# A change to a kernel

A Trainium2 kernel in Tile. Each change is traced through the code before it is run; then its result is given, and at the end why.

## The inputs

From the reference program:

~~~python
D_MODEL = 1024
BATCH = 1
SEQ = 1024
DEPTH = 1
N_HEADS_A = 4
HEAD_QK = 64
HEAD_V = 2 * HEAD_QK
ATTN_WIDTH = N_HEADS_A * HEAD_V
Q_BLOCK = 128
CONV_WIDTH = 512
CONV_KERNEL = 31
Q_COLS = N_HEADS_A * 2 * HEAD_QK
K_COLS = N_HEADS_A * 2 * HEAD_QK
V_COLS = ATTN_WIDTH
GLU_COLS = 2 * CONV_WIDTH
GATE_COLS = 2 * D_MODEL
IN_COLS = Q_COLS + K_COLS + V_COLS + GLU_COLS + GATE_COLS
D_FF = ((8 * D_MODEL + 3 * 256 - 1) // (3 * 256)) * 256
N_BUCKETS = 32
MAX_EXACT = 16
MAX_DISTANCE = 128
EPS = 1e-6
NEG_INF = -1e30
kernel_name = 'hybrid_diffattn_conformer_adaln_block'
_first_inputs = setup_inputs
_narrow_inputs = setup_inputs
~~~

The reference program's inputs, by name, type and shape:

~~~text
x: float32 [1, 1024, 1024]
c: float32 [1, 1024]
w_ada: float32 [1, 1024, 6144]
b_ada: float32 [1, 6144]
norm1_g: float32 [1, 1024]
norm2_g: float32 [1, 1024]
final_g: float32 [1024]
w_in: float32 [1, 1024, 4608]
lambda_q1: float32 [1, 64]
lambda_k1: float32 [1, 64]
lambda_q2: float32 [1, 64]
lambda_k2: float32 [1, 64]
rel_bias: float32 [32, 4]
attn_sub_g: float32 [1, 128]
w_o_attn: float32 [1, 512, 1024]
conv_w: float32 [1, 31, 512]
conv_b: float32 [1, 512]
conv_ln_g: float32 [1, 512]
conv_ln_b: float32 [1, 512]
w_o_conv: float32 [1, 512, 1024]
b_o_conv: float32 [1, 1024]
w_out: float32 [1, 1024, 1024]
w_ffn_in: float32 [1, 1024, 5632]
w_ffn_out: float32 [1, 2816, 1024]
~~~

## The kernel

This version passes the check below.

~~~python
import math
from contextlib import ExitStack
import concourse.bass as bass
import concourse.tile as tile
from concourse import mybir
from concourse.masks import make_identity
from concourse._compat import with_exitstack
F32 = mybir.dt.float32
F32R = mybir.dt.float32r
AF = mybir.ActivationFunctionType
ALU = mybir.AluOpType
AX = mybir.AxisListType
P = 128
S = 1024
D = 1024
KD = D // P
H = 4
DQ = 64
CONV = 31
NCV = 4
DFF = 2816
NFF = DFF // P
EPS = 1e-6
LAM_INIT = 0.8 - 0.6 * math.exp(0.0)
N_BUCKETS = 32
HB = 512
NSLOT = 32
NXS = 8
NCA = 0
AO = 1
AA = 4
AG = 0
CVB = 512
A_MAX = 2.0 ** 64 * (1.0 - 2.0 ** -24)
SQ_MAX = 2.0 ** 118 * (1.0 - 2.0 ** -20)
O_BADA = 0
O_N1G = 48
O_N2G = 56
O_FG = 64
O_CB = 72
O_LNG = 76
O_LNB = 80
O_BOC = 84
O_SUBG = 92
O_C = 93
O_CW = 101
N_VEC = O_CW + NCV * CONV
@with_exitstack
def tile_hybrid_block(ctx: ExitStack, tc: tile.TileContext, xT, vecs, lamv, relb, bsel, bmask, jrev,
                      w_ada, w_v, w_in, w_oa, w_oc, w_out, w_fi, w_fo, outT):
    nc = tc.nc
    V, A, T, G = nc.vector, nc.scalar, nc.tensor, nc.gpsimd
    const = ctx.enter_context(tc.tile_pool(name="const", bufs=1))
    wp = ctx.enter_context(tc.tile_pool(name="wp", bufs=2))
    tp = ctx.enter_context(tc.tile_pool(name="tp", bufs=4))
    sp = ctx.enter_context(tc.tile_pool(name="sp", bufs=NSLOT))
    dp = ctx.enter_context(tc.tile_pool(name="dp", bufs=1, space=bass.MemoryType.DRAM))
    def slot(name, dt=F32):
        return sp.tile([P, S], dt, tag="s4", name=name)
    def t2(name, dt=F32):
        return tp.tile([P, HB], dt, tag="t2", name=name)
    def hf_sl(hf):
        return slice(hf * HB, (hf + 1) * HB)
    def split_hi(dst, src, scale=1.0):
        return A.activation(dst, src, AF.Copy, scale=scale)
    def split(hi, lo, src):
        split_hi(hi, src)
        V.tensor_tensor(out=lo, in0=src, in1=hi.bitcast(F32), op=ALU.subtract)
    def load_w(src, n, name):
        raw = wp.tile([P, D], F32, tag="wraw", name=f"wr_{name}")
        hi = wp.tile([P, D], F32R, tag="whi", name=f"wh_{name}")
        lo = wp.tile([P, D], F32R, tag="wlo", name=f"wl_{name}")
        nc.sync.dma_start(raw[:, :n], src)
        split(hi[:, :n], lo[:, :n], raw[:, :n])
        return hi, lo
    def mm3(out, sh, sl, mh, ml, start, stop):
        T.matmul(out, sh, mh, start=start, stop=False)
        T.matmul(out, sh, ml, start=False, stop=False)
        T.matmul(out, sl, mh, start=False, stop=stop)
    def gemm_half(ps, w, acts, hf):
        n = len(acts)
        for k, (ah, al) in enumerate(acts):
            ks = slice(k * P, (k + 1) * P)
            mm3(ps, w[0][:, ks], w[1][:, ks], ah[:, hf_sl(hf)], al[:, hf_sl(hf)], k == 0, k == n - 1)
    def rstd_from(ps, n, scale):
        r = t2("rstd")
        A.activation(r[:, :n], ps[:, :n], AF.Ln, bias=eps, scale=scale)
        A.activation(r[:, :n], r[:, :n], AF.Exp, scale=-0.5)
        return r
    def ada_accum(eng, acc, chunk):
        eng.tensor_scalar(out=acc, in0=chunk(0), scalar1=cact[:, 0:1], scalar2=None, op0=ALU.mult)
        for k in range(1, KD):
            eng.scalar_tensor_tensor(out=acc, in0=chunk(k), scalar=cact[:, k:k + 1], in1=acc,
                                     op0=ALU.mult, op1=ALU.add)
    def col(g, k):
        return cols[:, g * KD + k:g * KD + k + 1]
    def ada_finish(g, k, ps):
        i = g * KD + k
        if g in (1, 4):
            og = (O_N1G if g == 1 else O_N2G) + k
            V.scalar_tensor_tensor(out=col(g, k), in0=ps, scalar=bada[:, i:i + 1], in1=vec[:, og:og + 1],
                                   op0=ALU.add, op1=ALU.mult)
        else:
            V.tensor_tensor(out=col(g, k), in0=ps, in1=bada[:, i:i + 1], op=ALU.add)
    ada_todo = [(g, k) for g in (2, 4, 3, 5) for k in range(KD)]
    ada_open = []
    def ada_step(bank, pool, bufs):
        if ada_open:
            g, k, acc = ada_open.pop()
            ps = bank("cps")
            T.matmul(ps[:, 0:1], acc, ones[:, 0:1], start=True, stop=True)
            ada_finish(g, k, ps[:, 0:1])
        if ada_todo:
            g, k = ada_todo.pop(0)
            ch = pool.tile([P, D], F32, tag="ada1", name="ada1", bufs=bufs)
            nc.sync.dma_start(ch, w_ada[g, k])
            acc = tp.tile([P, P], F32, tag="acc1", name="acc1", bufs=2)
            ada_accum(V, acc, lambda kk: ch[:, kk * P:(kk + 1) * P])
            ada_open.append((g, k, acc))
    def conv_fill(p):
        prio = tc.cur_priority
        tc.cur_priority = prio + 6000
        cv.append(slot(f"cv{p}"))
        cw = O_CW + p * CONV
        for a in range(0, S, CVB):
            out = cv[p]
            V.tensor_scalar(out=out[:, a:a + CVB], in0=u[p][:, a:a + CVB], scalar1=vec[:, cw + CONV - 1:cw + CONV],
                            scalar2=vec[:, O_CB + p:O_CB + p + 1], op0=ALU.mult, op1=ALU.add)
            for s in range(1, CONV):
                lo = max(a, s)
                V.scalar_tensor_tensor(out=out[:, lo:a + CVB], in0=u[p][:, lo - s:a + CVB - s],
                                       scalar=vec[:, cw + CONV - 1 - s:cw + CONV - s], in1=out[:, lo:a + CVB],
                                       op0=ALU.mult, op1=ALU.add)
        tc.cur_priority = prio
    vec = const.tile([P, N_VEC], F32, name="vec")
    nc.sync.dma_start(vec, vecs)
    ident = const.tile([P, P], F32, name="ident")
    ones = const.tile([P, P], F32, name="ones")
    G.memset(ones, 1.0)
    make_identity(nc, ident)
    eps = const.tile([P, 1], F32, name="eps")
    G.memset(eps, EPS)
    eps64 = const.tile([P, 1], F32, name="eps64")
    G.memset(eps64, EPS * 2.0 ** -64)
    heps = const.tile([P, 1], F32, name="heps")
    G.memset(heps, EPS * 2.0 ** -3)
    cact = const.tile([P, KD], F32, name="cact")
    silu_c = A.activation(cact, vec[:, O_C:O_C + KD], AF.Silu)
    def ln_exp_table(after):
        with tc.issue_after(after.ins):
            return A.preload_act_table_set("natural_log_exp_and_others")
    ln_exp_table(silu_c)
    bada = const.tile([P, 6 * KD], F32, name="bada")
    V.tensor_copy(bada, vec[:, O_BADA:O_BADA + 6 * KD])
    for g in (1, 4):
        V.tensor_scalar(out=bada[:, g * KD:(g + 1) * KD], in0=bada[:, g * KD:(g + 1) * KD], scalar1=1.0, scalar2=None,
                        op0=ALU.add)
    cols = const.tile([P, 6 * KD], F32, name="cols")
    hhi = [slot(f"hhi{k}", F32R) for k in range(KD)]
    hlo = [slot(f"hlo{k}", F32R) for k in range(KD)]
    hacts = list(zip(hhi, hlo))
    vf = []
    aT = []
    u = []
    cv = []
    with tc.tile_pool(name="psS", bufs=2, space=bass.MemoryType.PSUM) as psS, \
            tc.tile_pool(name="psG", bufs=2, space=bass.MemoryType.PSUM) as psG, \
            tc.tile_pool(name="psT", bufs=2, space=bass.MemoryType.PSUM) as psT:
        def bankT(name):
            return psT.tile([P, HB], F32, tag="T", name=name)
        def bankG(name):
            return psG.tile([P, HB], F32, tag="G", name=name)
        def rms_stat(get):
            ps = bankT("stat")
            for k in range(KD):
                sq = t2("sq")
                A.activation(sq, get(k), AF.Square)
                T.matmul(ps, ones, sq, start=(k == 0), stop=(k == KD - 1))
            return rstd_from(ps, HB, 1.0 / D)
        def make_h(k, hf, xf, rstd, eng):
            hs = hf_sl(hf)
            eng.tensor_tensor(out=xf, in0=xf, in1=rstd, op=ALU.mult)
            A.activation(xf, xf, AF.Identity, bias=col(0, k), scale=col(1, k))
            split(hhi[k][:, hs], hlo[k][:, hs], xf)
        def qk_tiles(h):
            return ([slot(f"qp{h}{j}", F32R) for j in range(2)], [slot(f"kd{h}{j}", F32R) for j in range(2)],
                    slot(f"kl{h}", F32R))
        def rows(j):
            return slice(j * DQ, (j + 1) * DQ)
        def evac_q(ps, qk, hf):
            hs = hf_sl(hf)
            for j in range(2):
                q = qk[0][j]
                split_hi(q[rows(j), hs], ps[rows(j)], -0.125)
                V.scalar_tensor_tensor(out=q[rows(1 - j), hs], in0=ps[rows(j)], scalar=-0.125,
                                       in1=q.bitcast(F32)[rows(j), hs], op0=ALU.mult, op1=ALU.subtract)
        def evac_k(ps, qk, hf):
            hs = hf_sl(hf)
            for j in range(2):
                kd = qk[1][j]
                split_hi(kd[rows(j), hs], ps[rows(j)])
                split_hi(kd[rows(1 - j), hs], ps[rows(j)])
                V.tensor_tensor(out=qk[2][rows(j), hs], in0=ps[rows(j)], in1=kd.bitcast(F32)[rows(j), hs],
                                op=ALU.subtract)
        def evac_v(ps, t):
            for h in range(H):
                split_hi(vf[h][:, t * P:(t + 1) * P], ps[:, h * P:(h + 1) * P])
        with tc.tile_pool(name="st", bufs=2) as st:
            def xtile(k, hf):
                t = st.tile([P, HB], F32, tag="xs", name=f"xs{k}", bufs=8)
                nc.sync.dma_start(t, xT[k][:, hf_sl(hf)])
                return t
            def ada_load():
                ch = st.tile([P, 2, D], F32, tag="ada", name="adac", bufs=3)
                k = len(adas)
                for g in range(2):
                    nc.sync.dma_start(ch[:, g, :], w_ada[g, k])
                adas.append(ch)
            def wv_load():
                k = len(wvh)
                wl = slot(f"wvl{k}", F32R)
                wh = slot(f"wvh{k}", F32R)
                wr = wp.tile([P, D], F32, tag="wraw", name="wvr")
                nc.sync.dma_start(wr.rearrange("p (a n) -> p a n", a=2), w_v[k:k + 2].rearrange("a p n -> p a n"))
                split(wh, wl, wr)
                wvh.extend([wh[:, 0:HB], wh[:, HB:S]])
                wvl.extend([wl[:, 0:HB], wl[:, HB:S]])
            warm = bankT("warm")
            for _ in range(20):
                T.matmul(warm[:, 0:P], ones, ones, start=True, stop=True)
            adas, wvh, wvl = [], [], []
            ada_load()
            xs = [xtile(k, 0) for k in range(KD)]
            wv_load()
            ada_load()
            ada_load()
            qk = qk_tiles(0)
            rstd0 = rms_stat(lambda k: xs[k])
            xs1 = []
            wqk = []
            for k in range(KD):
                ch = adas[k]
                acc = st.tile([P, 2, P], F32, tag="acc", name="acc")
                ada_accum(V, acc, lambda kk: ch[:, :, kk * P:(kk + 1) * P])
                cps = bankT("cps")
                for g in range(2):
                    T.matmul(cps[:, g:g + 1], acc[:, g, :], ones[:, 0:1], start=True, stop=True)
                for g in range(2):
                    ada_finish(g, k, cps[:, g:g + 1])
                make_h(k, 0, xs[k], rstd0, G)
                if k == 0:
                    vps = [psS.tile([P, S], F32, tag="S", name="vacc") for _ in range(2)]
                    wqk = [load_w(w_in[j * H], D, f"qk0{j}") for j in range(2)]
                    gps = [bankG("g0q"), bankG("g0k")]
                ks = slice(k * P, (k + 1) * P)
                for t in range(4):
                    tcs = slice(t * P, (t + 1) * P)
                    mm3(vps[t // 2][:, hf_sl(t % 2)], hhi[k][:, tcs], hlo[k][:, tcs], wvh[k], wvl[k],
                        k == 0, k == KD - 1)
                for j, w in enumerate(wqk):
                    mm3(gps[j], w[0][:, ks], w[1][:, ks], hhi[k][:, 0:HB], hlo[k][:, 0:HB], k == 0, k == KD - 1)
                if k % 2 == 1 and k < KD - 1:
                    wv_load()
                if k + 3 < KD:
                    ada_load()
                xs1.append(xtile(k, 1))
            vf.extend(slot(f"vf{h}") for h in range(H))
            rstd1 = rms_stat(lambda k: xs1[k])
            for t in range(4):
                evac_v(vps[t // 2][:, hf_sl(t % 2)], t)
            evac_q(gps[0], qk, 0)
            evac_k(gps[1], qk, 0)
            for k in range(KD):
                make_h(k, 1, xs1[k], rstd1, V)
            gps = [bankG("g1q"), bankG("g1k")]
            vps = [psS.tile([P, S], F32, tag="S", name="vacc") for _ in range(2)]
            for k in range(KD):
                ks = slice(k * P, (k + 1) * P)
                for j, w in enumerate(wqk):
                    mm3(gps[j], w[0][:, ks], w[1][:, ks], hhi[k][:, HB:S], hlo[k][:, HB:S], k == 0, k == KD - 1)
                for t in range(4, 8):
                    tcs = slice(t * P, (t + 1) * P)
                    mm3(vps[t // 2 - 2][:, hf_sl(t % 2)], hhi[k][:, tcs], hlo[k][:, tcs], wvh[k], wvl[k],
                        k == 0, k == KD - 1)
            evac_q(gps[0], qk, 1)
            evac_k(gps[1], qk, 1)
            for t in range(4, 8):
                evac_v(vps[t // 2 - 2][:, hf_sl(t % 2)], t)
        ax = ctx.enter_context(ExitStack())
        wt = ax.enter_context(tc.tile_pool(name="wt", bufs=8))
        Bw = wt.tile([P, H, 2 * P], F32, name="Bw", tag="Bw", bufs=1)
        nlam = const.tile([P, 1], F32, name="nlam")
        g08 = const.tile([P, 1], F32, name="g08")
        lt = tp.tile([P, 4, DQ], F32, tag="lt", name="lt", bufs=1)
        nc.sync.dma_start(lt, lamv.partition_broadcast(P))
        le = tp.tile([P, 2], F32, tag="le", name="le", bufs=1)
        for j in range(2):
            V.tensor_tensor(out=lt[:, 2 * j, :], in0=lt[:, 2 * j, :], in1=lt[:, 2 * j + 1, :], op=ALU.mult)
            V.tensor_reduce(out=le[:, j:j + 1], in_=lt[:, 2 * j, :], axis=AX.X, op=ALU.add)
        A.activation(le, le, AF.Exp)
        V.tensor_tensor(out=nlam, in0=le[:, 0:1], in1=le[:, 1:2], op=ALU.subtract)
        V.tensor_scalar(out=nlam, in0=nlam, scalar1=LAM_INIT, scalar2=-1.0, op0=ALU.add, op1=ALU.mult)
        V.tensor_scalar(out=g08, in0=vec[:, O_SUBG:O_SUBG + 1], scalar1=(1.0 - LAM_INIT) * 2.0 ** -32, scalar2=None,
                        op0=ALU.mult)
        rb = tp.tile([N_BUCKETS, H], F32, tag="rb", name="rb", bufs=1)
        nc.sync.dma_start(rb, relb)
        bs = t2("bs")
        nc.sync.dma_start(bs[:N_BUCKETS, 0:384], bsel)
        bm = t2("bm")
        nc.sync.dma_start(bm[:H, 0:384], bmask)
        bps = bankT("bps")
        T.matmul(bps[:H, 0:384], rb, bs[:N_BUCKETS, 0:384], start=True, stop=True)
        V.tensor_tensor(out=bm[:H, 0:384], in0=bps[:H, 0:384], in1=bm[:H, 0:384], op=ALU.add)
        brow = dp.tile([H, 384], F32, name="brow")
        nc.sync.dma_start(brow, bm[:H, 0:384])
        jr = tp.tile([P, P], F32, tag="acc1", name="jr", bufs=2)
        nc.sync.dma_start(jr, jrev)
        for hp in range(0, H, 2):
            hk = t2("hk")
            for j in range(2):
                r0 = brow[hp + j:hp + j + 1, 0:256]
                nc.sync.dma_start(hk[:, j * 2 * P:(j + 1) * 2 * P],
                                  bass.AP(tensor=r0.tensor, offset=r0.offset, ap=[[1, P], [1, 2 * P]]))
            hps = bankT("hps")
            T.matmul(hps, jr, hk, start=True, stop=True)
            V.tensor_copy(Bw[:, hp:hp + 2, :].rearrange("p a n -> p (a n)"), hps)
        def gemm_qk(h):
            qk = qk_tiles(h)
            for j, ev in ((1, evac_k), (0, evac_q)):
                w = load_w(w_in[j * H + h], D, f"qk{h}{j}")
                for hf in range(2):
                    ps = bankG("gqk")
                    gemm_half(ps, w, hacts, hf)
                    ev(ps, qk, hf)
            return qk
        def softmax_block(h, i, qk):
            n = (i + 1) * P
            qs = slice(i * P, (i + 1) * P)
            mn = tp.tile([P, 4], F32, tag="mn", name="mn", bufs=4)
            ls = tp.tile([P, 2], F32, tag="ls", name="ls", bufs=4)
            w0 = max(0, i - 1) * P
            bw = Bw[:, h, :] if i >= 1 else Bw[:, h, P:2 * P]
            def scores(j, ps):
                q, kd, kl = qk[0][j], qk[1][j], qk[2]
                for c0 in range(0, n, HB):
                    cs = slice(c0, min(n, c0 + HB))
                    T.matmul(ps[:, cs], q[:, qs], kd[:, cs], start=True, stop=False)
                    T.matmul(ps[:, cs], q[rows(j), qs], kl[rows(j), cs], start=False, stop=True)
            def softmax(j, ps, e):
                init = mn[:, 2 + j:3 + j] if i >= 2 else 3.0e38
                V.tensor_tensor_reduce(out=ps[:, w0:n], in0=ps[:, w0:n], in1=bw, scale=1.0, scalar=init,
                                       op0=ALU.add, op1=ALU.min, accum_out=mn[:, j:j + 1])
                return A.activation(e[:, :n], ps[:, :n], AF.Exp, bias=mn[:, j:j + 1], scale=-1.0,
                                    accum_out=ls[:, j:j + 1])
            if n <= HB:
                pt = psS.tile([P, S], F32, tag="S", name="sc")
                et = wt.tile([P, S], F32, tag="e", name="e", bufs=4)
                pss = [pt[:, hf_sl(j)] for j in range(2)]
                es = [et[:, hf_sl(j)] for j in range(2)]
                for j in range(2):
                    scores(j, pss[j])
                if i >= 2:
                    V.tensor_reduce(out=mn[:, 2:4], in_=pt.rearrange("p (j n) -> p j n", j=2)[:, :, 0:w0], axis=AX.X,
                                    op=ALU.min)
                for j in range(2):
                    last = softmax(j, pss[j], es[j])
            else:
                es = []
                for j in range(2):
                    ps = psS.tile([P, S], F32, tag="S", name="sc")
                    scores(j, ps)
                    V.tensor_reduce(out=mn[:, 2 + j:3 + j], in_=ps[:, 0:w0], axis=AX.X, op=ALU.min)
                    e = wt.tile([P, S], F32, tag="e", name="e", bufs=4)
                    last = softmax(j, ps, e)
                    es.append(e)
            V.reciprocal(ls, ls)
            V.tensor_scalar(out=es[1][:, :n], in0=es[1][:, :n], scalar1=ls[:, 1:2], scalar2=nlam, op0=ALU.mult,
                            op1=ALU.mult)
            V.scalar_tensor_tensor(out=es[0][:, :n], in0=es[0][:, :n], scalar=ls[:, 0:1], in1=es[1][:, :n],
                                   op0=ALU.mult, op1=ALU.add)
            return es[0], last
        def av_pair(h, jp, ws, vh, vl):
            tiles = []
            for t in range(jp + 1):
                last = t == jp
                wps = bankT("wps")
                for kb in (2 * t, 2 * t + 1):
                    for qi in range(2):
                        if kb > 2 * jp + qi:
                            continue
                        c0 = (kb - 2 * t) * 2 * P + qi * P
                        if last and kb == 2 * jp + 1:
                            c0 = 2 * P
                        T.transpose(wps[:, c0:c0 + P], ws[qi][:, kb * P:(kb + 1) * P], ident)
                n = 3 * P if last else 4 * P
                th = wt.tile([P, HB], F32R, tag="wt", name="wth")
                tl = wt.tile([P, HB], F32R, tag="wt", name="wtl")
                split(th[:, :n], tl[:, :n], wps[:, :n])
                tiles.append((th, tl))
            av = bankT("av")
            nkb = 2 * jp + 2
            for kb in range(nkb):
                th, tl = tiles[kb // 2]
                ks = slice(kb * P, (kb + 1) * P)
                if kb == nkb - 1:
                    o, cs = av[:, P:2 * P], slice(2 * P, 3 * P)
                else:
                    o, cs = av[:, 0:2 * P], slice((kb % 2) * 2 * P, (kb % 2) * 2 * P + 2 * P)
                mm3(o, vh[:, ks], vl[:, ks], th[:, cs], tl[:, cs], kb == 0, kb == nkb - 1)
            V.tensor_scalar(out=aT[h][:, jp * 2 * P:(jp + 1) * 2 * P], in0=av[:, 0:2 * P], scalar1=A_MAX, scalar2=-A_MAX,
                            op0=ALU.min, op1=ALU.max)
        def a_norm(h, hf):
            hs = hf_sl(hf)
            af = aT[h][:, hs]
            sq = t2("asq")
            A.activation(sq, af, AF.Square, scale=2.0 ** -5)
            ps = bankT("astat")
            T.matmul(ps, ones, sq, start=True, stop=True)
            sc = 2.0 ** (10 - 7 - 64)
            r = t2("arstd")
            A.activation(r, ps, AF.Ln, bias=eps64, scale=sc)
            A.activation(r, r, AF.Exp, scale=-0.5)
            last = A.activation(sq, r, AF.Square)
            V.scalar_tensor_tensor(out=sq, in0=ps, scalar=heps, in1=sq, op0=ALU.add, op1=ALU.mult)
            A.activation(sq, sq, AF.Copy, bias=1.5, scale=-0.5 * sc)
            V.tensor_tensor(out=r, in0=r, in1=sq, op=ALU.mult)
            V.scalar_tensor_tensor(out=r, in0=ps, scalar=SQ_MAX, in1=r, op0=ALU.is_lt, op1=ALU.mult)
            V.scalar_tensor_tensor(out=af, in0=af, scalar=g08, in1=r, op0=ALU.mult, op1=ALU.mult)
            return last
        def glu(p):
            ut = slot(f"u{p}")
            gt = slot(f"gt{p}")
            u.append(ut)
            for i, t in ((0, ut), (1, gt)):
                w = load_w(w_in[2 * H + NCV * i + p], D, f"gl{p}{i}")
                for hf in range(2):
                    ps = bankG("gl")
                    gemm_half(ps, w, hacts, hf)
                    A.activation(t[:, hf_sl(hf)], ps, AF.Copy)
            return gt
        for h in range(H):
            aT.append(slot(f"a{h}"))
            vh = slot(f"vh{h}", F32R)
            vl = slot(f"vl{h}", F32R)
            split(vh, vl, vf[h])
            for jp in range(3, -1, -1):
                ws = [softmax_block(h, 2 * jp + qi, qk) for qi in range(2)]
                av_pair(h, jp, [w for w, _ in ws], vh, vl)
                if AA >= 4 or AA > jp:
                    ada_step(bankT, wt, 1)
                if jp == 2:
                    a_norm(h, 1)
                elif jp == 0:
                    last = a_norm(h, 0)
            gt = glu(h)
            with tc.issue_after(last.ins):
                sig = A.activation(gt, gt, AF.Sigmoid)
            if h < H - 1:
                ln_exp_table(sig)
            V.tensor_tensor(out=u[h], in0=u[h], in1=gt, op=ALU.mult)
            if h < NCA:
                conv_fill(h)
            if h < H - 1:
                qk = gemm_qk(h + 1)
        ax.close()
    with tc.tile_pool(name="ps2", bufs=6, space=bass.MemoryType.PSUM) as ps2, \
            tc.tile_pool(name="ps3", bufs=2, space=bass.MemoryType.PSUM) as ps3, \
            tc.tile_pool(name="sx", bufs=NXS) as sx:
        def xslot(name, dt=F32):
            return sx.tile([P, S], dt, tag="x4", name=name)
        def bank(name):
            return ps2.tile([P, HB], F32, tag="B", name=name)
        def bank3(name):
            return ps3.tile([P, HB], F32, tag="C", name=name)
        aacts = []
        for h in range(H):
            th = slot(f"ah{h}", F32R)
            tl = slot(f"al{h}", F32R)
            split(th, tl, aT[h])
            aacts.append((th, tl))
        for p in range(NCA, NCV):
            conv_fill(p)
        cacts = []
        def conv_norm():
            mus, rs = [], []
            for hf in range(2):
                hs = hf_sl(hf)
                ps = bank3("mu")
                for p in range(NCV):
                    T.matmul(ps, ones, cv[p][:, hs], start=(p == 0), stop=(p == NCV - 1))
                mu = t2("mu")
                A.activation(mu, ps, AF.Copy, scale=1.0 / (NCV * P))
                mus.append(mu)
            for hf in range(2):
                hs = hf_sl(hf)
                pv = bank3("var")
                for p in range(NCV):
                    cf = cv[p][:, hs]
                    V.tensor_tensor(out=cf, in0=cf, in1=mus[hf], op=ALU.subtract)
                    sq = t2("csq")
                    A.activation(sq, cf, AF.Square)
                    T.matmul(pv, ones, sq, start=(p == 0), stop=(p == NCV - 1))
                rs.append(rstd_from(pv, HB, 1.0 / (NCV * P)))
            for p in range(NCV):
                ch, cl = slot(f"cvh{p}", F32R), slot(f"cvl{p}", F32R)
                cacts.append((ch, cl))
                for hf in range(2):
                    cf = cv[p][:, hf_sl(hf)]
                    V.tensor_tensor(out=cf, in0=cf, in1=rs[hf], op=ALU.mult)
                A.activation(cv[p], cv[p], AF.Silu, bias=vec[:, O_LNB + p:O_LNB + p + 1],
                             scale=vec[:, O_LNG + p:O_LNG + p + 1])
                split(ch, cl, cv[p])
        GA = 2 * H + 2 * NCV
        y = []
        for m in range(KD):
            yf = xslot(f"y{m}")
            y.append(yf)
            wg = load_w(w_in[GA + m], D, f"ga{m}")
            for hf in range(2):
                ps = bank("ga")
                gemm_half(ps, wg, hacts, hf)
                A.activation(yf[:, hf_sl(hf)], ps, AF.Sigmoid)
            wo = load_w(w_oa[m], HB, f"oa{m}")
            for hf in range(2):
                ps = bank("oa")
                gemm_half(ps, wo, aacts, hf)
                V.tensor_tensor(out=yf[:, hf_sl(hf)], in0=ps, in1=yf[:, hf_sl(hf)], op=ALU.mult)
        sgcs = []
        for m in range(KD):
            wg = load_w(w_in[GA + KD + m], D, f"gc{m}")
            sg = slot(f"sgc{m}")
            sgcs.append(sg)
            for hf in range(2):
                ps = bank("gc")
                gemm_half(ps, wg, hacts, hf)
                A.activation(sg[:, hf_sl(hf)], ps, AF.Sigmoid)
                if AG:
                    ada_step(bank3, sx, 2)
        conv_norm()
        yacts = []
        for m in range(KD):
            wo = load_w(w_oc[m], HB, f"oc{m}")
            yh = slot(f"yh{m}", F32R)
            yl = slot(f"yl{m}", F32R)
            yacts.append((yh, yl))
            if AO:
                ada_step(bank3, sx, 2)
            for hf in range(2):
                hs = hf_sl(hf)
                sg = sgcs[m][:, hs]
                ps = bank("oc")
                gemm_half(ps, wo, cacts, hf)
                V.scalar_tensor_tensor(out=sg, in0=ps, scalar=vec[:, O_BOC + m:O_BOC + m + 1],
                                       in1=sg, op0=ALU.add, op1=ALU.mult)
                V.tensor_tensor(out=sg, in0=y[m][:, hs], in1=sg, op=ALU.add)
                split(yh[:, hs], yl[:, hs], sg)
        x1 = [slot(f"x1_{m}") for m in range(KD)]
        h2hi = [slot(f"h2h{m}", F32R) for m in range(KD)]
        h2lo = [slot(f"h2l{m}", F32R) for m in range(KD)]
        for hf in range(2):
            hs = hf_sl(hf)
            st = bank3("st2")
            for m in range(KD):
                nc.sync.dma_start(x1[m][:, hs], xT[m][:, hs])
                w = load_w(w_out[m], D, f"wo{hf}{m}")
                ada_step(bank3, sx, 2)
                ps = bank("wo")
                gemm_half(ps, w, yacts, hf)
                V.scalar_tensor_tensor(out=x1[m][:, hs], in0=ps, scalar=col(2, m), in1=x1[m][:, hs],
                                       op0=ALU.mult, op1=ALU.add)
                sq = t2("sq2")
                A.activation(sq, x1[m][:, hs], AF.Square)
                T.matmul(st, ones, sq, start=(m == 0), stop=(m == KD - 1))
            r = rstd_from(st, HB, 1.0 / D)
            for m in range(KD):
                lf = t2("h2f")
                V.tensor_tensor(out=lf, in0=x1[m][:, hs], in1=r, op=ALU.mult)
                A.activation(lf, lf, AF.Identity, bias=col(3, m), scale=col(4, m))
                split(h2hi[m][:, hs], h2lo[m][:, hs], lf)
        h2acts = [(h2hi[m], h2lo[m]) for m in range(KD)]
        GS = 4
        groups = [list(range(a, min(a + GS, NFF))) for a in range(0, NFF, GS)]
        for gi, grp in enumerate(groups):
            g_acts = []
            for f in grp:
                wg = load_w(w_fi[f], D, f"fg{f}")
                wu = load_w(w_fi[NFF + f], D, f"fu{f}")
                gh = slot(f"gh{f}", F32R)
                gl = slot(f"gl{f}", F32R)
                for hf in range(2):
                    hs = hf_sl(hf)
                    pg = bank("fg")
                    gemm_half(pg, wg, h2acts, hf)
                    sg = t2("fsg")
                    A.activation(sg, pg, AF.Silu)
                    pu = bank("fu")
                    gemm_half(pu, wu, h2acts, hf)
                    lf = t2("gf")
                    V.tensor_tensor(out=lf, in0=pu, in1=sg, op=ALU.mult)
                    split(gh[:, hs], gl[:, hs], lf)
                g_acts.append((gh, gl))
            n = len(grp)
            last = gi == len(groups) - 1
            if not last:
                for m in range(KD):
                    w = load_w(w_fo[m][:, grp[0] * P:(grp[0] + n) * P], n * P, f"fo{gi}{m}")
                    for hf in range(2):
                        hs = hf_sl(hf)
                        ps = bank("fo")
                        gemm_half(ps, w, g_acts, hf)
                        V.scalar_tensor_tensor(out=x1[m][:, hs], in0=ps, scalar=col(5, m), in1=x1[m][:, hs],
                                               op0=ALU.mult, op1=ALU.add)
            else:
                wl = []
                for q in range(0, KD, S // (n * P)):
                    nm = S // (n * P)
                    lo = slot("fol", F32R)
                    hi = slot("foh", F32R)
                    raw = wp.tile([P, D], F32, tag="wraw", name="for")
                    nc.sync.dma_start(raw.rearrange("p (m c) -> p m c", m=nm),
                                      w_fo[q:q + nm, :, grp[0] * P:(grp[0] + n) * P].rearrange("m p c -> p m c"))
                    split(hi, lo, raw)
                    for i in range(nm):
                        wl.append((hi[:, i * n * P:(i + 1) * n * P], lo[:, i * n * P:(i + 1) * n * P]))
                for hf in range(2):
                    hs = hf_sl(hf)
                    stf = bank3("stf")
                    for m in range(KD):
                        ps = bank("fo")
                        gemm_half(ps, wl[m], g_acts, hf)
                        V.scalar_tensor_tensor(out=x1[m][:, hs], in0=ps, scalar=col(5, m), in1=x1[m][:, hs],
                                               op0=ALU.mult, op1=ALU.add)
                        sq = t2("sq3")
                        A.activation(sq, x1[m][:, hs], AF.Square)
                        T.matmul(stf, ones, sq, start=(m == 0), stop=(m == KD - 1))
                    r = rstd_from(stf, HB, 1.0 / D)
                    for m in range(KD):
                        V.scalar_tensor_tensor(out=x1[m][:, hs], in0=x1[m][:, hs], scalar=vec[:, O_FG + m:O_FG + m + 1],
                                               in1=r, op0=ALU.mult, op1=ALU.mult)
                        nc.sync.dma_start(outT[m][:, hs], x1[m][:, hs])
def _bias_consts():
    import numpy as np
    j = np.arange(384)
    dist = 255 - j
    n = np.maximum(dist, 0)
    large = 16 + (np.log(np.maximum(n, 1).astype(np.float32) / np.float32(16))
                  / np.float32(math.log(128 / 16)) * np.float32(16)).astype(np.int32)
    bucket = np.where(n < 16, n, np.minimum(large, N_BUCKETS - 1))
    sel = np.zeros((N_BUCKETS, 384), np.float32)
    for i in range(384):
        if dist[i] >= 0:
            sel[bucket[i], i] -= 1.0
            sel[N_BUCKETS - 1, i] += 1.0
    mask = np.where(dist < 0, np.float32(1e30), np.float32(0.0)).astype(np.float32)
    return sel, np.ascontiguousarray(np.broadcast_to(mask, (H, 384)))
def kernel(x, c, w_ada, b_ada, norm1_g, norm2_g, final_g, w_in, lambda_q1, lambda_k1, lambda_q2, lambda_k2,
           rel_bias, attn_sub_g, w_o_attn, conv_w, conv_b, conv_ln_g, conv_ln_b, w_o_conv, b_o_conv,
           w_out, w_ffn_in, w_ffn_out):
    import numpy as np
    import concourse.bacc as bacc
    from concourse.bass_utils import run_bass_kernel_spmd
    def slabs(w):
        k, n = w.shape
        return np.ascontiguousarray(np.transpose(w.reshape(k // P, P, n // P, P), (2, 1, 0, 3))).reshape(n // P, P, k)
    def vcol(v):
        return np.transpose(np.reshape(v, (-1, P)))
    asn = np.asarray
    x, c, w_ada, w_in = asn(x), asn(c), asn(w_ada), asn(w_in)
    xT = np.ascontiguousarray(np.transpose(x[0])).reshape(KD, P, S)
    cw = np.transpose(asn(conv_w)[0].reshape(CONV, NCV, P), (2, 1, 0)).reshape(P, NCV * CONV)
    vecs = np.ascontiguousarray(np.concatenate(
        [vcol(asn(b_ada)[0]), vcol(asn(norm1_g)[0]), vcol(asn(norm2_g)[0]), vcol(asn(final_g)), vcol(asn(conv_b)[0]),
         vcol(asn(conv_ln_g)[0]), vcol(asn(conv_ln_b)[0]), vcol(asn(b_o_conv)[0]), vcol(asn(attn_sub_g)[0]),
         vcol(c[0]), cw], axis=1))
    lamv = np.ascontiguousarray(np.concatenate(
        [asn(lambda_q1)[0], asn(lambda_k1)[0], asn(lambda_q2)[0], asn(lambda_k2)[0]])).reshape(4, DQ)
    sel, mask = _bias_consts()
    wada = np.ascontiguousarray(np.transpose(w_ada[0].reshape(KD, P, 6, KD, P), (2, 3, 1, 0, 4))).reshape(6, KD, P, D)
    wv = np.ascontiguousarray(w_in[0][:, 1024:1536]).reshape(KD, P, HB)
    wi = slabs(np.concatenate([w_in[0][:, :1024], w_in[0][:, 1536:]], axis=1))
    named = [
        ("xT", xT), ("vecs", vecs), ("lamv", lamv), ("relb", np.ascontiguousarray(asn(rel_bias))),
        ("bsel", sel), ("bmask", mask), ("jrev", np.ascontiguousarray(np.eye(P, dtype=np.float32)[::-1])), ("w_ada", wada), ("w_v", wv), ("w_in", wi),
        ("w_oa", slabs(asn(w_o_attn)[0])), ("w_oc", slabs(asn(w_o_conv)[0])), ("w_out", slabs(asn(w_out)[0])),
        ("w_fi", slabs(asn(w_ffn_in)[0])), ("w_fo", slabs(asn(w_ffn_out)[0])),
    ]
    nc = bacc.Bacc("TRN2", target_bir_lowering=False, num_devices=1)
    arrays, args = {}, []
    for n, a in named:
        arrays[f"in_{n}"] = a
        args.append(nc.dram_tensor(f"in_{n}", a.shape, mybir.dt.from_np(a.dtype), kind="ExternalInput").ap())
    out = nc.dram_tensor("out_0_dram", (KD, P, S), F32, kind="ExternalOutput").ap()
    with tile.TileContext(nc) as tc:
        tile_hybrid_block(tc, *args, out)
    print("SCHED", tc.stats.sim_time_ns)
    r = run_bass_kernel_spmd(nc, [arrays], core_ids=[0])
    oT = r.results[0]["out_0_dram"]
    return np.ascontiguousarray(np.transpose(oT.reshape(D, S))).reshape(1, S, D)
~~~

## The check

Each version is built for the chip and then run in the instruction-level simulator with its race detector on. The run must end, and the outputs must be finite and agree with the reference within bounds. A version can fail by a data race, a semaphore race, a deadlock, NaN or inf, wrong values, a read of memory that it has not written, or a refusal by the build. The simulator fills memory that was never written with NaN and refuses most reads of bytes that still belong to an earlier tile. Tile gives a tile its slot at its first write; tiles of one tag take their slots in the order in which the code first writes them, while other ready work may be reordered; a deadlock over slots is found when the kernel is built.

## Change 1, to the kernel above

~~~diff
--- before.py
+++ after.py
@@ -26,9 +26,11 @@
 HB = 512
 NSLOT = 32
 NXS = 8
+E2A = 2000
+NAD = 5
 NCA = 0
 AO = 1
-AA = 4
+AA = 2
 AG = 0
 CVB = 512
 A_MAX = 2.0 ** 64 * (1.0 - 2.0 ** -24)
@@ -42,11 +44,10 @@
 O_LNB = 80
 O_BOC = 84
 O_SUBG = 92
-O_C = 93
-O_CW = 101
+O_CW = 93
 N_VEC = O_CW + NCV * CONV
 @with_exitstack
-def tile_hybrid_block(ctx: ExitStack, tc: tile.TileContext, xT, vecs, lamv, relb, bsel, bmask, jrev,
+def tile_hybrid_block(ctx: ExitStack, tc: tile.TileContext, xT, vecs, cvec, lamv, relb, bsel, bmask, jrev,
                       w_ada, w_v, w_in, w_oa, w_oc, w_out, w_fi, w_fo, outT):
     nc = tc.nc
     V, A, T, G = nc.vector, nc.scalar, nc.tensor, nc.gpsimd
@@ -87,36 +88,22 @@
         A.activation(r[:, :n], ps[:, :n], AF.Ln, bias=eps, scale=scale)
         A.activation(r[:, :n], r[:, :n], AF.Exp, scale=-0.5)
         return r
-    def ada_accum(eng, acc, chunk):
-        eng.tensor_scalar(out=acc, in0=chunk(0), scalar1=cact[:, 0:1], scalar2=None, op0=ALU.mult)
-        for k in range(1, KD):
-            eng.scalar_tensor_tensor(out=acc, in0=chunk(k), scalar=cact[:, k:k + 1], in1=acc,
-                                     op0=ALU.mult, op1=ALU.add)
     def col(g, k):
         return cols[:, g * KD + k:g * KD + k + 1]
-    def ada_finish(g, k, ps):
+    def ada_sum(g, k, ch):
         i = g * KD + k
+        V.tensor_tensor_reduce(out=ch, in0=ch, in1=crow, scale=1.0, scalar=bada[:, i:i + 1], op0=ALU.mult, op1=ALU.add,
+                               accum_out=col(g, k))
         if g in (1, 4):
             og = (O_N1G if g == 1 else O_N2G) + k
-            V.scalar_tensor_tensor(out=col(g, k), in0=ps, scalar=bada[:, i:i + 1], in1=vec[:, og:og + 1],
-                                   op0=ALU.add, op1=ALU.mult)
-        else:
-            V.tensor_tensor(out=col(g, k), in0=ps, in1=bada[:, i:i + 1], op=ALU.add)
+            V.tensor_tensor(out=col(g, k), in0=col(g, k), in1=vec[:, og:og + 1], op=ALU.mult)
     ada_todo = [(g, k) for g in (2, 4, 3, 5) for k in range(KD)]
-    ada_open = []
-    def ada_step(bank, pool, bufs):
-        if ada_open:
-            g, k, acc = ada_open.pop()
-            ps = bank("cps")
-            T.matmul(ps[:, 0:1], acc, ones[:, 0:1], start=True, stop=True)
-            ada_finish(g, k, ps[:, 0:1])
+    def ada_step(pool, bufs):
         if ada_todo:
             g, k = ada_todo.pop(0)
             ch = pool.tile([P, D], F32, tag="ada1", name="ada1", bufs=bufs)
             nc.sync.dma_start(ch, w_ada[g, k])
-            acc = tp.tile([P, P], F32, tag="acc1", name="acc1", bufs=2)
-            ada_accum(V, acc, lambda kk: ch[:, kk * P:(kk + 1) * P])
-            ada_open.append((g, k, acc))
+            ada_sum(g, k, ch)
     def conv_fill(p):
         prio = tc.cur_priority
         tc.cur_priority = prio + 6000
@@ -144,8 +131,9 @@
     G.memset(eps64, EPS * 2.0 ** -64)
     heps = const.tile([P, 1], F32, name="heps")
     G.memset(heps, EPS * 2.0 ** -3)
-    cact = const.tile([P, KD], F32, name="cact")
-    silu_c = A.activation(cact, vec[:, O_C:O_C + KD], AF.Silu)
+    crow = const.tile([P, D], F32, name="crow")
+    nc.sync.dma_start(crow, cvec.partition_broadcast(P))
+    silu_c = A.activation(crow, crow, AF.Silu)
     def ln_exp_table(after):
         with tc.issue_after(after.ins):
             return A.preload_act_table_set("natural_log_exp_and_others")
@@ -211,11 +199,12 @@
                 nc.sync.dma_start(t, xT[k][:, hf_sl(hf)])
                 return t
             def ada_load():
-                ch = st.tile([P, 2, D], F32, tag="ada", name="adac", bufs=3)
                 k = len(adas)
+                adas.append([])
                 for g in range(2):
-                    nc.sync.dma_start(ch[:, g, :], w_ada[g, k])
-                adas.append(ch)
+                    ch = st.tile([P, D], F32, tag="ada", name="adac", bufs=NAD)
+                    nc.sync.dma_start(ch, w_ada[g, k])
+                    adas[k].append(ch)
             def wv_load():
                 k = len(wvh)
                 wl = slot(f"wvl{k}", F32R)
@@ -239,14 +228,8 @@
             xs1 = []
             wqk = []
             for k in range(KD):
-                ch = adas[k]
-                acc = st.tile([P, 2, P], F32, tag="acc", name="acc")
-                ada_accum(V, acc, lambda kk: ch[:, :, kk * P:(kk + 1) * P])
-                cps = bankT("cps")
                 for g in range(2):
-                    T.matmul(cps[:, g:g + 1], acc[:, g, :], ones[:, 0:1], start=True, stop=True)
-                for g in range(2):
-                    ada_finish(g, k, cps[:, g:g + 1])
+                    ada_sum(g, k, adas[k][g])
                 make_h(k, 0, xs[k], rstd0, G)
                 if k == 0:
                     vps = [psS.tile([P, S], F32, tag="S", name="vacc") for _ in range(2)]
@@ -291,7 +274,7 @@
         Bw = wt.tile([P, H, 2 * P], F32, name="Bw", tag="Bw", bufs=1)
         nlam = const.tile([P, 1], F32, name="nlam")
         g08 = const.tile([P, 1], F32, name="g08")
-        lt = tp.tile([P, 4, DQ], F32, tag="lt", name="lt", bufs=1)
+        lt = t2("lt")[:, 0:4 * DQ].rearrange("p (a n) -> p a n", a=4)
         nc.sync.dma_start(lt, lamv.partition_broadcast(P))
         le = tp.tile([P, 2], F32, tag="le", name="le", bufs=1)
         for j in range(2):
@@ -313,8 +296,8 @@
         V.tensor_tensor(out=bm[:H, 0:384], in0=bps[:H, 0:384], in1=bm[:H, 0:384], op=ALU.add)
         brow = dp.tile([H, 384], F32, name="brow")
         nc.sync.dma_start(brow, bm[:H, 0:384])
-        jr = tp.tile([P, P], F32, tag="acc1", name="jr", bufs=2)
-        nc.sync.dma_start(jr, jrev)
+        jr = t2("jr")
+        nc.sync.dma_start(jr[:, 0:P], jrev)
         for hp in range(0, H, 2):
             hk = t2("hk")
             for j in range(2):
@@ -322,7 +305,7 @@
                 nc.sync.dma_start(hk[:, j * 2 * P:(j + 1) * 2 * P],
                                   bass.AP(tensor=r0.tensor, offset=r0.offset, ap=[[1, P], [1, 2 * P]]))
             hps = bankT("hps")
-            T.matmul(hps, jr, hk, start=True, stop=True)
+            T.matmul(hps, jr[:, 0:P], hk, start=True, stop=True)
             V.tensor_copy(Bw[:, hp:hp + 2, :].rearrange("p a n -> p (a n)"), hps)
         def gemm_qk(h):
             qk = qk_tiles(h)
@@ -374,8 +357,12 @@
                     last = softmax(j, ps, e)
                     es.append(e)
             V.reciprocal(ls, ls)
-            V.tensor_scalar(out=es[1][:, :n], in0=es[1][:, :n], scalar1=ls[:, 1:2], scalar2=nlam, op0=ALU.mult,
-                            op1=ALU.mult)
+            if n >= E2A:
+                V.tensor_tensor(out=ls[:, 1:2], in0=ls[:, 1:2], in1=nlam, op=ALU.mult)
+                last = A.activation(es[1][:, :n], es[1][:, :n], AF.Copy, scale=ls[:, 1:2])
+            else:
+                V.tensor_scalar(out=es[1][:, :n], in0=es[1][:, :n], scalar1=ls[:, 1:2], scalar2=nlam, op0=ALU.mult,
+                                op1=ALU.mult)
             V.scalar_tensor_tensor(out=es[0][:, :n], in0=es[0][:, :n], scalar=ls[:, 0:1], in1=es[1][:, :n],
                                    op0=ALU.mult, op1=ALU.add)
             return es[0], last
@@ -447,7 +434,7 @@
                 ws = [softmax_block(h, 2 * jp + qi, qk) for qi in range(2)]
                 av_pair(h, jp, [w for w, _ in ws], vh, vl)
                 if AA >= 4 or AA > jp:
-                    ada_step(bankT, wt, 1)
+                    ada_step(wt, 1)
                 if jp == 2:
                     a_norm(h, 1)
                 elif jp == 0:
@@ -535,7 +522,7 @@
                 gemm_half(ps, wg, hacts, hf)
                 A.activation(sg[:, hf_sl(hf)], ps, AF.Sigmoid)
                 if AG:
-                    ada_step(bank3, sx, 2)
+                    ada_step(sx, 2)
         conv_norm()
         yacts = []
         for m in range(KD):
@@ -544,7 +531,7 @@
             yl = slot(f"yl{m}", F32R)
             yacts.append((yh, yl))
             if AO:
-                ada_step(bank3, sx, 2)
+                ada_step(sx, 2)
             for hf in range(2):
                 hs = hf_sl(hf)
                 sg = sgcs[m][:, hs]
@@ -563,7 +550,7 @@
             for m in range(KD):
                 nc.sync.dma_start(x1[m][:, hs], xT[m][:, hs])
                 w = load_w(w_out[m], D, f"wo{hf}{m}")
-                ada_step(bank3, sx, 2)
+                ada_step(sx, 2)
                 ps = bank("wo")
                 gemm_half(ps, w, yacts, hf)
                 V.scalar_tensor_tensor(out=x1[m][:, hs], in0=ps, scalar=col(2, m), in1=x1[m][:, hs],
@@ -671,15 +658,15 @@
     vecs = np.ascontiguousarray(np.concatenate(
         [vcol(asn(b_ada)[0]), vcol(asn(norm1_g)[0]), vcol(asn(norm2_g)[0]), vcol(asn(final_g)), vcol(asn(conv_b)[0]),
          vcol(asn(conv_ln_g)[0]), vcol(asn(conv_ln_b)[0]), vcol(asn(b_o_conv)[0]), vcol(asn(attn_sub_g)[0]),
-         vcol(c[0]), cw], axis=1))
+         cw], axis=1))
     lamv = np.ascontiguousarray(np.concatenate(
         [asn(lambda_q1)[0], asn(lambda_k1)[0], asn(lambda_q2)[0], asn(lambda_k2)[0]])).reshape(4, DQ)
     sel, mask = _bias_consts()
-    wada = np.ascontiguousarray(np.transpose(w_ada[0].reshape(KD, P, 6, KD, P), (2, 3, 1, 0, 4))).reshape(6, KD, P, D)
+    wada = np.ascontiguousarray(np.transpose(w_ada[0])).reshape(6, KD, P, D)
     wv = np.ascontiguousarray(w_in[0][:, 1024:1536]).reshape(KD, P, HB)
     wi = slabs(np.concatenate([w_in[0][:, :1024], w_in[0][:, 1536:]], axis=1))
     named = [
-        ("xT", xT), ("vecs", vecs), ("lamv", lamv), ("relb", np.ascontiguousarray(asn(rel_bias))),
+        ("xT", xT), ("vecs", vecs), ("cvec", np.ascontiguousarray(c[0])), ("lamv", lamv), ("relb", np.ascontiguousarray(asn(rel_bias))),
         ("bsel", sel), ("bmask", mask), ("jrev", np.ascontiguousarray(np.eye(P, dtype=np.float32)[::-1])), ("w_ada", wada), ("w_v", wv), ("w_in", wi),
         ("w_oa", slabs(asn(w_o_attn)[0])), ("w_oc", slabs(asn(w_o_conv)[0])), ("w_out", slabs(asn(w_out)[0])),
         ("w_fi", slabs(asn(w_ffn_in)[0])), ("w_fo", slabs(asn(w_ffn_out)[0])),
~~~

### Trace

1. The diff in order.
 - Constants: `E2A = 2000`, `NAD = 5`, `AA` 4 to 2, `O_C` removed, `O_CW` 101 to 93. The signature gains `cvec`.
 - `ada_accum`, `ada_finish` and the open list go; `ada_sum` does a `tensor_tensor_reduce` of `ch` with `crow` into `col(g, k)`. `ada_step` loses its PSUM bank and its `acc1` tile.
 - `cact` [P, 8] becomes `crow` [P, 1024], loaded by a broadcast DMA and passed through Silu in place.
 - `ada_load` takes two [P, D] tiles of tag `ada` with 5 slots, in place of one [P, 2, D] with 3.
 - The first loop calls `ada_sum` and drops the `acc` and `cps` matmuls.
 - `lt` and `jr` move to tag `t2`; the `jr` matmul slices `0:P`.
 - `softmax_block` gains a branch on `n >= E2A`.
 - `ada_step` call sites lose an argument.
 - Host: `vecs` without c, new `wada` layout, new input `cvec`.

2. Vector offsets. The host columns are 48+8+8+8+4+4+4+8+1 = 93, then `cw` with 4*31 = 124, so the width is 217. `O_CW = 93` and `N_VEC = 217` agree, and `O_SUBG = 92` is the last column before. `O_C` was read only by the old Silu. `named` puts `cvec` between `vecs` and `lamv`, as the signature does.

3. Does `ada_sum` compute the same number? `wada[g,k,p,d]` is `w_ada[0][d, g*1024 + k*128 + p]`, since the transpose gives (6144, 1024) and 6144 = 6*8*128. `crow[p, d]` is silu(c[d]) on every partition. The existing softmax use passes `scalar=init` as the start of the `op1` reduction, so here the result is `bada[p,i]` + sum over d. For g of 1 or 4 `bada` already holds the +1 from the loop over `(1, 4)`, and the second instruction multiplies by the norm gain: (1 + scale)*gain as before. It is 1024 terms accumulated in fp32, with no narrow dtype. This matches.

4. Operand legality. `out=ch, in0=ch, in1=crow` are all SBUF, fp32, [128, 1024], starting at partition 0; `bada[:, i:i+1]` and `accum_out=col` are [128, 1] at partition 0. The Trainium skill's VectorE page warns of two SBUF inputs that start in different quadrants; here both start in quadrant 0. In-place output at equal addresses is an exact overlap, as in the existing in-place `ps[:, w0:n]`, and each element is written after its own read.

5. Who writes `crow` before its first read? The DMA `nc.sync.dma_start(crow, cvec.partition_broadcast(P))`, then Silu on ScalarE, then `ada_sum` on VectorE; all three name the tile `crow`, so the dependencies are recorded. `c[0]` has 1024 values, as the old `vcol(c[0])` with 8 columns needed, and broadcasts to [128, 1024]. The preload of the Ln/Exp set is still issued after `silu_c.ins`.

6. Is the multiply after the accumulator output ordered? The same skill page says a VectorE statistic used by the next VectorE op is read stale without a semaphore. Here `V.tensor_tensor(out=col(g, k), in0=col(g, k), ...)` directly follows `accum_out=col(g, k)`. Both accesses go through the tile `cols`, and Tile records read-after-write and emits the wait, so no hand-made order is lost. `make_h` reads `col(0,k)` and `col(1,k)` on ScalarE through the same tile.

7. Can the `ada` ring with 5 slots deadlock? Before the loop three `ada_load` calls make 6 tiles: a00, a01, a10, a11, a20, a21. Tile a21 must wait for `ada_sum(0, 0, a00)`. That needs `bada`, `crow` and a00, all loaded ahead of a21, and no later DMA. `rms_stat` needs `xs`, also loaded earlier. At k=0 both sums run, a21 takes one slot, and of the next pair a30 takes the other; a31 waits for `ada_sum(0, 1, a10)`. `load_w` for `wqk` comes after a21 in the code, but a21's release does not depend on `wqk`. A middle trip, k=3: a60 and a61 wait only on sums up to index 4, whose tiles come earlier. At k=4 the last pair, index 7, is requested; k=5..7 request none. Each wait points to an earlier tile, so there is no cycle.

8. Tag `t2`, 4 slots: after `rstd1` come lt, bs, bm, jr, hk, hk. If rstd1 still holds one slot, lt, bs and bm take three and jr waits for rstd1's `make_h` readers or lt's reduces; none of those reads jr. hk then needs a slot: lt frees after its `tensor_reduce`, bs after the `bps` matmul, bm after the `brow` DMA. jr is held to the second `hps` matmul, leaving three slots for two hk tiles. Closed by the readers preceding in every case.
 `jr` writes columns 0 to 127 only, and the matmul reads `jr[:, 0:P]`: nothing unwritten. `lt` covers 4*64 = 256 of 512 columns and only those are read.

9. Are all columns ready when read? `ada_todo` has 32 entries, in groups 2, 4, 3, 5. With `AA = 2`, steps run at jp = 1 and 0: 2 per head, 8 in total, so group 2. The `oc` loop adds 8: group 4. The hf=0 pass over `w_out` adds 8: group 3, its last at m=7, before the `h2f` loop reads `col(3, m)` and `col(4, m)`. The hf=1 pass does group 5, before the FFN. `col(2, m)` is done before the `w_out` loop. Nothing lags by a step now, since the sum is traced in the same call. Halving `AA` therefore leaves no column unwritten.

10. Space, in bytes per partition.
 - s4: 32*4096 = 131072. wp: 6*4096 = 24576. t2: 4*2048 = 8192.
 - wt phase: Bw 4096, e 16384, wt 16384, ada1 4096 = 40960. The sx phase is also 32768 + 8192 = 40960.
 - Subtotal 204800.
 - const, with 32-byte rounding: vec 896, ident 512, ones 512, three eps 96, crow 4096, bada 192, cols 192, nlam and g08 64 = 6560.
 - tp small: le 32, rb 32, mn 128, ls 128 = 320.
 - Total 211680. The Trainium skill's SBUF page gives about 208 KiB usable, so about 1,200 bytes remain. It fits, narrowly; moving `lt` and `jr` and dropping the `acc1` tile of `ada_step` freed 2048.
 - The st phase has 16384 + 20480 = 36864, less than 40960.

11. The branch `n >= E2A`: n is at most 1024, so the old path is always taken. In PSUM, removing `cps` only relieves tag T; the one-column matmuls and their waits go together. Every `ada_step` call has the new two-argument form, including the one under `AG`.

12. Weighing. No wrong index, unwritten read or cycle was found. The riskiest new access is `accum_out=col(g, k)` followed at once by a read of that column; Tile's tracking of `cols` closes it. The residual doubt is the SBUF margin of about 1.2 KB, which depends on the exact usable size, and the builder's acceptance of an add reduction with a pointer start. The forecast is a pass.

Verdict before the run: it passes the check (chance of passing: 86 in 100).

### Result

The version passed the check.

## Why change 1 passed

A near version read memory that it had not written, or went out of bounds:

~~~text
RuntimeError: Attempt to read data for sbuf tensor cols_91 (id: 14) accessed memory that's uninitialized
~~~

From that version to this one (the hunks that bear on the fault; 10 others are left out):

~~~diff
--- before.py
+++ after.py
@@ -27,9 +27,11 @@
 NSLOT = 32
 NXS = 8
+E2A = 2000
+NAD = 5
 NCA = 0
 AO = 1
 AA = 2
 AG = 0
-CVB = 1024
+CVB = 512
 A_MAX = 2.0 ** 64 * (1.0 - 2.0 ** -24)
 SQ_MAX = 2.0 ** 118 * (1.0 - 2.0 ** -20)
@@ -88,34 +89,20 @@
         A.activation(r[:, :n], r[:, :n], AF.Exp, scale=-0.5)
         return r
-    def ada_accum(eng, acc, chunk):
-        eng.tensor_scalar(out=acc, in0=chunk(0), scalar1=cact[:, 0:1], scalar2=None, op0=ALU.mult)
-        for k in range(1, KD):
-            eng.scalar_tensor_tensor(out=acc, in0=chunk(k), scalar=cact[:, k:k + 1], in1=acc,
-                                     op0=ALU.mult, op1=ALU.add)
     def col(g, k):
         return cols[:, g * KD + k:g * KD + k + 1]
-    def ada_finish(g, k, ps):
+    def ada_sum(g, k, ch):
         i = g * KD + k
+        V.tensor_tensor_reduce(out=ch, in0=ch, in1=crow, scale=1.0, scalar=bada[:, i:i + 1], op0=ALU.mult, op1=ALU.add,
+                               accum_out=col(g, k))
         if g in (1, 4):
             og = (O_N1G if g == 1 else O_N2G) + k
-            V.scalar_tensor_tensor(out=col(g, k), in0=ps, scalar=bada[:, i:i + 1], in1=vec[:, og:og + 1],
-                                   op0=ALU.add, op1=ALU.mult)
-        else:
-            V.tensor_tensor(out=col(g, k), in0=ps, in1=bada[:, i:i + 1], op=ALU.add)
+            V.tensor_tensor(out=col(g, k), in0=col(g, k), in1=vec[:, og:og + 1], op=ALU.mult)
     ada_todo = [(g, k) for g in (2, 4, 3, 5) for k in range(KD)]
-    ada_open = []
-    def ada_step(bank, pool, bufs):
-        if ada_open:
-            g, k, acc = ada_open.pop()
-            ps = bank("cps")
-            T.matmul(ps[:, 0:1], acc, ones[:, 0:1], start=True, stop=True)
-            ada_finish(g, k, ps[:, 0:1])
+    def ada_step(pool, bufs):
         if ada_todo:
             g, k = ada_todo.pop(0)
             ch = pool.tile([P, D], F32, tag="ada1", name="ada1", bufs=bufs)
             nc.sync.dma_start(ch, w_ada[g, k])
-            acc = tp.tile([P, P], F32, tag="acc1", name="acc1", bufs=2)
-            ada_accum(V, acc, lambda kk: ch[:, kk * P:(kk + 1) * P])
-            ada_open.append((g, k, acc))
+            ada_sum(g, k, ch)
     def conv_fill(p):
         prio = tc.cur_priority
@@ -448,5 +435,5 @@
                 av_pair(h, jp, [w for w, _ in ws], vh, vl)
                 if AA >= 4 or AA > jp:
-                    ada_step(bankT, wt, 1)
+                    ada_step(wt, 1)
                 if jp == 2:
                     a_norm(h, 1)
@@ -545,5 +532,5 @@
             yacts.append((yh, yl))
             if AO:
-                ada_step(bank3, sx, 2)
+                ada_step(sx, 2)
             for hf in range(2):
                 hs = hf_sl(hf)
@@ -564,5 +551,5 @@
                 nc.sync.dma_start(x1[m][:, hs], xT[m][:, hs])
                 w = load_w(w_out[m], D, f"wo{hf}{m}")
-                ada_step(bank3, sx, 2)
+                ada_step(sx, 2)
                 ps = bank("wo")
                 gemm_half(ps, w, yacts, hf)
~~~

The weakest place is whether `cols` is full before the `h2f` loop reads `col(3, m)` and `col(4, m)`.

With `AA = 2` the pass makes 8 `ada_step` calls in attention, 8 in the `oc` loop and 8 in the `hf` = 0 pass over `w_out`: 24, exactly groups 2, 4 and 3 of `ada_todo`. There is no call to spare.

It holds because the new `ada_step` ends in `ada_sum(g, k, ch)`, which writes `col(g, k)` in the call that takes the entry. Call 24 writes `col(3, 7)`, and the `h2f` loop is traced after it.

The near version has the same `AA = 2` and the same calls, but its `ada_step` only appends the entry it takes to `ada_open`; `ada_finish` for that entry runs in the following call. After 24 calls 23 columns are finished. `col(3, 7)` would be written by the first call of the `hf` = 1 pass, after the `h2f` loop of `hf` = 0 has read it as `bias`. By the same count `col(5, 7)`, taken by call 32, the last, is never finished, though the FFN reads it. The message names `cols_91` as uninitialized and gives no column; `col(3, 7)` is read first in the code, so it is the likely one, and both come from the same lag. The rule is in the message and the stated check: a read of unwritten bytes by an operand such as this `bias` is refused.

The first kernel kept the lag safely: `AA = 4` gives 16 calls in attention, hence 32 by that point.

The trace in hindsight. The forecast was right. Step 9 decided it: it counts 8, 8 and 8 calls and states that "Nothing lags by a step now", which is the near version's fault. Step 12 nevertheless ranked the `accum_out` read-back as the riskiest access.

Step 11 is false in "removing `cps` only relieves tag T": the old calls `ada_step(bank3, sx, 2)` also took `cps` from tag "C".

The space sum of step 10 recounts to 211680 bytes, about 1,200 below the usable size of about 208 KiB. The pass settles that the build accepts this footprint and the add reduction with a pointer start, the two doubts left open. It does not settle the chip.

To carry over. When a deferred step list is called fewer times, count calls up to the first reader of each result, and check whether a result is written in its own call or one call later.
